# A change to a kernel

A Trainium2 kernel in Tile. Each change is traced through the code before it is run; then its result is given, and at the end why.

## The inputs

From the reference program:

~~~python
D_MODEL = 1024
BATCH = 1
SEQ = 512
DEPTH = 1
N_META = 16
CHUNK = 128
ROPE_BASE = 10000.0
EPS = 1e-6
MLA_HEADS = 8
MLA_Q_LORA = 384
MLA_KV_LORA = 256
MLA_NOPE = 64
MLA_ROPE = 32
MLA_V = 64
MLA_QK = MLA_NOPE + MLA_ROPE
RET_HEADS = 8
RET_DK = 64
RET_DV = 128
PEER_HEADS = 8
PEER_NKEYS = 128
PEER_EXPERTS = PEER_NKEYS * PEER_NKEYS
PEER_DQ = 128
PEER_TOPK = 16
PEER_BLOCK = 256
IN_SIZES = (MLA_Q_LORA, MLA_KV_LORA, MLA_ROPE, RET_HEADS * RET_DK, RET_HEADS * RET_DK,
            RET_HEADS * RET_DV, RET_HEADS * RET_DV, D_MODEL, D_MODEL)
IN_WIDTH = sum(IN_SIZES)
POOL_WINDOWS = (2, 4, 8, 16)
POOL_GROUPS = len(POOL_WINDOWS)
POOL_WIDTH = D_MODEL // 2
POOL_GW = POOL_WIDTH // POOL_GROUPS
N_HEADS = 16
HEAD_DIM = 64
N_KV_GROUPS = 2
HPG = N_HEADS // N_KV_GROUPS
NSA_WIDTH = N_HEADS * HEAD_DIM
KV_WIDTH = N_KV_GROUPS * HEAD_DIM
CMP_LEN = 32
CMP_STRIDE = 16
CMP_HIDDEN = 256
SEL_BLOCK = 64
N_SEL = 16
WINDOW = 512
Q_BLOCK = 64
SEL_BONUS = 1e4
NEG_INF = -1e30
def setup_inputs(seed=0):
    out = dict(first_inputs(seed))
    for name, value in second_inputs(seed + 1).items():
        if name != "x":
            out[name + "_2"] = value
    return out
def setup_inputs(seed=0):
    import zlib
    import numpy as np
    out = dict(_drawn_inputs(seed))
    spreads = {}
    factors = {'g_q_lora': 7.112,
     'g_kv_lora': 6.195,
     'g_qk_q': 7.521,
     'g_qk_k': 6.839,
     'g_ret_gn': 24.659,
     'pe_k_2': 57.013,
     'pe_v_2': 36.078,
     'g_ffn': 7.332,
     'norm_mix_2': 7.263,
     'pool_scale_2': 4.249,
     'w_ck1_2': 5.246,
     'w_ck2_2': 5.031,
     'norm_mlp_2': 3.056}
    for name, (base, spread) in spreads.items():
        noise = np.random.default_rng([zlib.crc32(name.encode()), seed]).standard_normal(out[name].shape)
        drawn = base * np.exp(spread * noise) if base else spread * noise
        out[name] = __import__('jax').numpy.asarray(drawn.astype(out[name].dtype))
    for name, factor in factors.items():
        out[name] = (out[name] * factor).astype(out[name].dtype)
    return out
~~~

## The kernel

This version passes the check below. Parts that the changes do not touch are left out, as marked.

~~~python
import math
from contextlib import ExitStack
import numpy as np
import concourse.bass as bass
import concourse.tile as tile
from concourse import mybir
F32 = mybir.dt.float32
F32R = mybir.dt.float32r
U32 = mybir.dt.uint32
I32 = mybir.dt.int32
AF = mybir.ActivationFunctionType
OP = mybir.AluOpType
AX = mybir.AxisListType
P = 128
T = 512
M = 16
L = T + M
NT = T // P
D = 1024
KD = D // P
EPS = 1e-6
NEG = -1e30
GT = 3
TD = 3 * P
TB = 16
NTB = TD // TB
SLOT = 8 * L
def _chunks(w, width):
    k, n = w.shape
    a = w.reshape(k // P, P, n // width, width).transpose(2, 1, 0, 3)
    return np.ascontiguousarray(a).reshape(n // width, P, (k // P) * width)
def _cols(v):
    return np.ascontiguousarray(np.asarray(v).reshape(-1, P).T)
def _rope_tab(pos, half, base=10000.0):
    inv = (np.float32(base) ** (-np.arange(half, dtype=np.float32) / np.float32(half))).astype(np.float32)
    ang = pos.astype(np.float32)[:, None] * inv[None, :]
    return np.cos(ang).astype(np.float32), np.sin(ang).astype(np.float32)
def _constants():
    f = np.float32
    ident = np.eye(P, dtype=f)
# ... lines 41 to 83 left out
C_ID, C_MASK, C_TRI, C_ONE, C_IOTA, C_INV, C_END = 0, 128, 640, 768, 772, 900, 1220
K_INV, K_CMP = 0, 64
# ... lines 86 to 140 left out
G_MIX, G_QL, G_KVL, G_FFN, G_MIX2, G_MLP2, G_FIN, G_POOL = 0, 8, 11, 13, 21, 29, 37, 45
def build(tc, A, OUT, tap=None):
    nc = tc.nc
    es = ExitStack()
    V, S, G, TE = nc.vector, nc.scalar, nc.gpsimd, nc.tensor
    if tap is None:
        tap = lambda *a: None
    def pool(name, bufs=1, stack=es, **kw):
        if kw.get("space") != bass.MemoryType.DRAM:
            kw["reuse_waits"] = "tile"
        return stack.enter_context(tc.tile_pool(name=name, bufs=bufs, **kw))
    cp = pool("cst")
    dp = pool("dram", space=bass.MemoryType.DRAM)
    banks = {}
    def psum(tag, n, stack):
        banks[tag] = (pool("psum" + tag, stack=stack, space=bass.MemoryType.PSUM), n)
    def bank(tag, name):
        p, n = banks[tag]
        return p.tile([P, 512], F32, name=name, tag=tag, bufs=n)
    def mmps(name="mm"):
        return bank("mm", name)
    def tpps(name="tp"):
        return bank("tp", name)
    cst = cp.tile([P, C_IOTA], F32, name="cstt")
    nc.sync.dma_start(cst, A["cst"][:, :C_IOTA])
    gcol = cp.tile([P, 49], F32, name="gcolt")
    nc.sync.dma_start(gcol, A["gcol"])
    eps = cp.tile([P, 1], F32, name="epst")
    V.memset(eps, EPS)
    ident = cst[:, C_ID:C_ID + P]
    ones = cst[:, C_ONE:C_ONE + 1]
    flip = [0]
    def split(src, hi, lo, lo_eng=None):
        S.copy(hi, src)
        (lo_eng or V).tensor_tensor(lo, src, hi.bitcast(F32), op=OP.subtract)
    wts = {}
    def weight_pool(stack, words=2048, tag="w", bufs=2):
        wts[tag] = (pool("wts" + tag, stack=stack), words, bufs)
    def weights(ap, n, lo_pool=3, tag="w"):
        wp, words, bufs = wts[tag]
        raw = wp.tile([P, words], F32, name=tag + "r", bufs=bufs)
        nc.sync.dma_start(raw[:, :n], ap)
        hi = wp.tile([P, words], F32R, name=tag + "h", bufs=2)
        lo = wp.tile([P, words], F32R, name=tag + "l", bufs=2)
        flip[0] += 1
        if isinstance(lo_pool, int):
            lo_pool = V if flip[0] % lo_pool else G
        split(raw[:, :n], hi[:, :n], lo[:, :n], lo_pool)
        return hi, lo
    def kview(pair, kt, width):
        return tuple([t[:, k * width:(k + 1) * width] for k in range(kt)] for t in pair)
    def wfm(name, c, kt=KD, width=P, c0=0):
        n = kt * width
        return kview(weights(A[name][c][:, c0:c0 + n], n, 2), kt, width)
    def mm3(out, l, r, first, last):
        (lh, ll), (rh, rl) = l, r
        TE.matmul(out, lh, rh, start=first, stop=False)
        TE.matmul(out, lh, rl, start=False, stop=False)
        TE.matmul(out, ll, rh, start=False, stop=last)
    def fm(out, w, act, c0, t0, n, kt=KD):
        for i, (a, b) in enumerate(((0, 0), (0, 1), (1, 0))):
            for k in range(kt):
                TE.matmul(out, w[a][k][:, c0:c0 + P], act[b][k][:, t0:t0 + n],
                          start=i == 0 and k == 0, stop=i == 2 and k == kt - 1)
    def tm(out, w, act, c0, n, t0, m, kt=KD):
        for i, (a, b) in enumerate(((0, 0), (1, 0), (0, 1))):
            for k in range(kt):
                TE.matmul(out, act[a][k][:, t0:t0 + m], w[b][k][:, c0:c0 + n],
                          start=i == 0 and k == 0, stop=i == 2 and k == kt - 1)
    def toks(n):
        return [(t, t * P, min(P, n - t * P)) for t in range((n + P - 1) // P)]
    def rstd_cols(sqs, n, width, out):
        ps = tpps(name="ssq")
        for t, t0, m in toks(n):
            for k, s in enumerate(sqs):
                TE.matmul(ps[:m, t:t + 1], s[:, t0:t0 + m], ones, start=k == 0, stop=k == len(sqs) - 1)
        for a, b, m in ((0, NT, P),) + (((NT, NT + 1, M),) if n > T else ()):
            S.activation(out[:m, a:b], ps[:m, a:b], AF.Sqrt, scale=1.0 / width, bias=eps[:m])
            V.reciprocal(out[:m, a:b], out[:m, a:b])
    def ks(t):
        return [t[:, k] for k in range(t.shape[1])]
    class Squares:
        def __init__(self, tp, n):
            self.tp, self.n, self.acc = tp, n, None
        def add(self, x, eng=None):
            q = two(self.tp, "sq")[:, :self.n]
            S.activation(q, x, AF.Square)
            if self.acc is None:
                self.acc = q
            else:
                (eng or G).tensor_tensor(self.acc, self.acc, q, op=OP.add)
        def row(self):
            n = self.n
            col = cp.tile([P, 8], F32, name="ncol", bufs=2)
            rstd_cols([self.acc], n, D, col)
            row = two(self.tp, "row")
            ps = tpps(name="nb")
            for t, t0, m in toks(T):
                TE.matmul(ps[:, t0:t0 + m], col[:m, t:t + 1].to_broadcast([m, P]), ident, start=True, stop=True)
            S.copy(row[:, :T], ps)
            if n > T:
                ps = tpps(name="nb")
                TE.matmul(ps[:, :M], col[:M, NT:NT + 1].to_broadcast([M, P]), ident[:M, :M], start=True, stop=True)
                S.copy(row[:, T:n], ps[:, :M])
            return row[:, :n]
    def norm_fm(src, sqs, g0, put):
        row = sqs.row()
        for k in range(KD):
            xn = two(sqs.tp, "xn")[:, :sqs.n]
            V.scalar_tensor_tensor(xn, src[k][:, :sqs.n], gcol[:, g0 + k:g0 + k + 1], row, op0=OP.mult, op1=OP.mult)
            put(k, xn)
    def put_split(hi, lo):
        def f(k, x):
            split(x, hi[k], lo[k], G if k % 3 == 2 else V)
        return f
    def rope_op(dst, src, c, sn, sp, shape, tp, add=None):
        m, h, w = shape
        hf = w // 2
        a = tp.tile([P, max(h, 4) * w if h > 1 else w], F32, name=f"ropea{h}", bufs=2)
        b = tp.tile([P, max(h, 4) * w if h > 1 else w], F32, name=f"ropeb{h}", bufs=2)
        a = a[:m, :h * w].rearrange("p (h d) -> p h d", h=h)
        b = b[:m, :h * w].rearrange("p (h d) -> p h d", h=h)
        if len(c) == 1:
            V.tensor_tensor(a, src, c[0], op=OP.mult)
        else:
            V.tensor_tensor(a[:, :, :hf], src[:, :, :hf], c[0], op=OP.mult)
            V.tensor_tensor(a[:, :, hf:], src[:, :, hf:], c[1], op=OP.mult)
        V.tensor_tensor(b[:, :, :hf], src[:, :, hf:], sn, op=OP.mult)
        V.tensor_tensor(b[:, :, hf:], src[:, :, :hf], sp, op=OP.mult)
        (add or G).tensor_tensor(dst, a, b, op=OP.add)
    def rope_tab(rope, off, w, m, h):
        hf = w // 2
        c = rope[:m, off:off + w][:, None, :].to_broadcast([m, h, w])
        sn = rope[:m, off + w:off + w + hf][:, None, :].to_broadcast([m, h, hf])
        sp = rope[:m, off + w + hf:off + 2 * w][:, None, :].to_broadcast([m, h, hf])
        return (c,), sn, sp
    def big(pool_, name, dt=F32, words=SLOT):
        return pool_.tile([P, words], dt, name=name, tag="s")
    def two(tp, name="t2", dt=F32):
        return tp.tile([P, L], dt, name=name, tag="t2")
    xp = pool("xhalf")
    def halves(name, tag, dt=F32):
        h = [xp.tile([P, 4, L], dt, name=name, tag=tag, bufs=2) for _ in range(2)]
        return h, [h[k // 4][:, k % 4] for k in range(KD)]
    hd = dp.tile([KD, P, T], F32, name="hd")
# ... lines 286 to 292 left out
    sp_ = pool("slots", bufs=10, stack=st)
    t2 = pool("mtwo", bufs=7, stack=st)
    sm_ = pool("msmall", stack=st)
    stm = ExitStack()
    tp = pool("mtmp", stack=stm)
    def half_slot(name, dt=F32):
        return sp_.tile([P, 4, L], dt, name=name, tag="h")
    def flat(t, n):
        return t.rearrange("p k t -> p (k t)")[:, :n]
    def mtwo(name="m2"):
        return tp.tile([P, L], F32, name=name, tag="m2", bufs=7)
    tap("norm1")
    src = A["hT"].rearrange("p (k t) -> p k t", k=KD)
    _, h1 = halves("h1", "xa")
    sqs = Squares(t2, L)
    for k in range(KD):
        nc.sync.dma_start(h1[k], src[:, k])
        sqs.add(h1[k], V if k % 2 else G)
    hn = (ks(hp.tile([P, KD, L], F32R, name="hnh")), halves("hnl", "xb", F32R)[1])
    rope = tp.tile([P, 320], F32, name="ropet")
    nc.sync.dma_start(rope, A["rope"][:, :320])
    gqk = tp.tile([P, 192], F32, name="gqkt")
    nc.sync.dma_start(gqk, A["gqk"].to_broadcast([P, 192]))
    norm_fm(h1, sqs, G_MIX, put_split(*hn))
    tap("latent")
    PIECES = ((0, L // 2), (L // 2, L))
    def latent(c, wname, kt, g0, n, pieces, rst):
        sq = []
        for k in range(kt):
            w = wfm(wname, k)
            s = mtwo()
            for a, b in pieces:
                ps = mmps()
                fm(ps[:, :b - a], w, hn, 0, a, b - a)
                g = gcol[:, g0 + k:g0 + k + 1]
                S.activation(c[0][k][:, a:b], ps[:, :b - a], AF.Copy, scale=g)
                V.scalar_tensor_tensor(c[1][k][:, a:b], ps[:, :b - a], g, c[0][k][:, a:b].bitcast(F32),
                                       op0=OP.mult, op1=OP.subtract)
                S.activation(s[:, a:b], ps[:, :b - a], AF.Square)
            sq.append(s)
        rstd_cols(sq, n, kt * P, rst)
        return c
    rq = tp.tile([P, 8], F32, name="rq")
    rkv = tp.tile([P, 8], F32, name="rkv")
    cq = latent(tuple(ks(half_slot(n, F32R)) for n in ("cqh", "cql")), "w_cq", 3, G_QL, T, ((0, T),), rq)
    c = ks(half_slot("ckv", F32R))
    ckv = latent((c[:2], c[2:]), "w_ckv", 2, G_KVL, L, PIECES, rkv)
    wkp = wfm("w_kpe", 0, width=32)
    kpe = tp.tile([P, 5, 32], F32, name="kpe")
    ssp = tp.tile([P, 8], F32, name="ssp")
    x = mtwo()
    for a, b in PIECES:
        ps = mmps()
        for k in range(KD):
            mm3(ps[:32, :b - a], (wkp[0][k], wkp[1][k]), (hn[0][k][:, a:b], hn[1][k][:, a:b]), k == 0, k == KD - 1)
        S.copy(x[:32, a:b], ps[:32, :b - a])
    pt = tpps(name="kpp")
    for t, t0, m in toks(L):
        TE.transpose(pt[:m, t * 32:(t + 1) * 32], x[:32, t0:t0 + m], ident[:32, :32])
    for t0, t1, m in ((0, NT, P), (NT, NT + 1, M)):
        h = t1 - t0
        pv = pt[:m, t0 * 32:t1 * 32].rearrange("p (t d) -> p t d", t=h)
        x = mtwo()
        xv = [x[:m, b * P:b * P + h * 32].rearrange("p (t d) -> p t d", t=h) for b in range(2)]
        S.activation(xv[0], pv, AF.Square)
        V.tensor_reduce(ssp[:m, t0:t1], xv[0], axis=AX.X, op=OP.add)
        V.tensor_tensor(xv[1], pv, gqk[:m, None, 160:192].to_broadcast([m, h, 32]), op=OP.mult)
# ... lines 360 to 362 left out
    ssq = tp.tile([P, NT, 8], F32, name="ssqq")
    sc = tp.tile([P, NT, 8], F32, name="scq")
    r2 = tp.tile([P, NT], F32, name="r2")
    V.tensor_tensor(r2, rq[:, :NT], rq[:, :NT], op=OP.mult)
    vm = tp.tile([P, 512], F32, name="vm")
    G.memset(vm, 0.0)
    qT, kT = [], []
    def mla_q(c):
# ... lines 371 to 373 left out
        for t, t0, m in toks(T):
# ... lines 375 to 383 left out
            x = tp.tile([P, 4, 32], F32, name="qx", bufs=2)
# ... lines 385 to 392 left out
        S.activation(z, z, AF.Sqrt, scale=1.0 / 96, bias=eps)
# ... lines 394 to 396 left out
    def mla_kv(c, va):
        w = wfm("w_ukv", c, 2, 512)
        kT.append(half_slot("kT"))
        for t, t0, m in toks(L):
# ... lines 401 to 414 left out
            rk = tp.tile([P, 4], F32, name="rk", bufs=2)[:m]
# ... lines 416 to 434 left out
    ktm = half_slot("rkt")[:, :, :T]
    def fm_pieces(w, pieces):
        x = two(t2)
        for a, b in pieces:
            ps = mmps()
            fm(ps[:, :b - a], w, hn, 0, a, b - a)
            S.copy(x[:, a:b], ps[:, :b - a])
        return x
    def ret_rope(x, j, n):
        C, Sn, xs = two(t2), two(t2), two(t2)
        nc.sync.dma_start(C[:, :n], A["ret"][j][:, :n])
        nc.sync.dma_start(Sn[:, :n], A["ret"][j][:, L:L + n])
        for b in range(4):
            nc.scalar.dma_start(xs[b * 32:b * 32 + 32, :n], x[(b ^ 1) * 32:(b ^ 1) * 32 + 32, :n])
        V.tensor_tensor(C[:, :n], x[:, :n], C[:, :n], op=OP.mult)
        V.tensor_tensor(xs[:, :n], xs[:, :n], Sn[:, :n], op=OP.mult)
        return C, xs
    def ret_k(j):
        r, xs = ret_rope(fm_pieces(wfm("w_rk", j), PIECES), j, L)
        G.tensor_tensor(kf[:, j], r, xs, op=OP.add)
        pt = mmps()
        for t, t0, m in ((0, 0, P), (1, P, P), (2, 2 * P, P), (3, T, M)):
            TE.transpose(pt[:m, t * P:(t + 1) * P], kf[:, j, t0:t0 + m], ident)
        V.tensor_copy(ktm[:, :3, j * P:(j + 1) * P], pt[:, :3 * P].rearrange("p (t c) -> p t c", t=3))
        V.tensor_copy(ktm[:M, 3, j * P:(j + 1) * P], pt[:M, 3 * P:])
    def ret_q(j):
        r, xs = ret_rope(fm_pieces(wfm("w_rq", j), ((0, T),)), 4 + j, T)
        for b in range(2):
            h = slice(b * 64, b * 64 + 64)
            (V if b else G).tensor_tensor(qz[2 * j + b][h, :T], r[h, :T], xs[h, :T], op=OP.add)
# ... lines 465 to 475 left out
    for j in range(2):
        pms.append(tp.tile([P, 8, M], F32, name=f"pm{j}"))
# ... lines 478 to 481 left out
    def mla_attend(i, c):
        n, t0 = (i + 1) * P, i * P
        mx = tp.tile([P, 3, 4], F32, name="mx", bufs=2)
        sm = tp.tile([P, 4], F32, name="sm", bufs=2)
# ... lines 486 to 515 left out
        pt = tpps()
        TE.transpose(pt[:, :P], pm.rearrange("p h k -> p (h k)"), ident)
        pT = tp.tile([P, T], F32, name="pT", bufs=2)
# ... lines 519 to 522 left out
        for j in range(i + 1):
# ... lines 524 to 526 left out
            pT = tp.tile([P, T], F32, name="pT", bufs=2)
# ... lines 528 to 541 left out
    def state():
        return sm_.tile([P, 4, P], F32, name="wst", bufs=2)
    wst = state()
    for h in range(8):
        x = fm_pieces(wfm("w_rv", h), PIECES)
        pt = tpps()
# ... lines 548 to 552 left out
        pt = tpps()
        TE.transpose(pt[:M, :P], x[:, T:L], ident)
        vmt = sm_.tile([M, P], F32, name="vmt", bufs=2)
# ... lines 556 to 564 left out
    ggn = sm_.tile([P, 8], F32, name="ggn")
    nc.sync.dma_start(ggn, A["ggn"])
    V.tensor_scalar(ggn, ggn, 0.5, None, op0=OP.mult)
    yrh = [half_slot("yrh", F32R) for _ in range(2)]
    yrl = yp_.tile([P, KD, T], F32R, name="yrl")
    yr = ([x for h in yrh for x in ks(h[:, :, :T])], ks(yrl))
    def ret_chunk(t):
        nonlocal wst
        t0 = t * P
        for jj in range(2):
# ... lines 575 to 578 left out
            sT = yp_.tile([P, 4, P], F32, name="sT", bufs=2)
# ... lines 580 to 587 left out
            st6 = sm_.tile([P, 4, 6], F32, name="st6", bufs=2)
            mv = sm_.tile([P, 4, 2], F32, name="mv", bufs=2)
# ... lines 590 to 592 left out
            rs = sm_.tile([P, 2, 4], F32, name="rs", bufs=2)
# ... lines 594 to 596 left out
            y = yp_.tile([P, 4, P], F32, name="ry", bufs=2)
# ... lines 598 to 607 left out
            z = yp_.tile([P, 4, P], F32, name="yz", bufs=2)
            V.tensor_tensor(z, pt.rearrange("p (h t) -> p h t", h=4), gg[jj][:, :, t0:t0 + P], op=OP.mult)
            split(z, yrh[jj][:, :, t0:t0 + P], yrl[:, 4 * jj:4 * jj + 4, t0:t0 + P], G)
        if t + 1 < NT:
            po = bank("o", "kv")
            for h in range(8):
                b = h % 2 * 64
                TE.matmul(po[b:b + 64, h // 2 * P:(h // 2 + 1) * P], ktm[:, t, h * 64:(h + 1) * 64],
                          rv[t // 2][:, t % 2, h * P:(h + 1) * P], start=True, stop=True)
            w = state()
            V.tensor_tensor(w, po.rearrange("p (j e) -> p j e", j=4), wst, op=OP.add)
            wst = w
    for h in range(8):
        w = wfm("w_rg", h)
        ps = mmps()
        fm(ps, w, hn, 0, 0, T)
        th, z = two(t2), two(t2)
        S.activation(th[:, :T], ps, AF.Tanh, scale=0.5)
        S.activation(z[:, :T], ps, AF.Copy, scale=ggn[:, h:h + 1])
        V.scalar_tensor_tensor(gg[h // 4][:, h % 4, :T], th[:, :T], 1.0, z[:, :T], op0=OP.add, op1=OP.mult)
    for t in range(NT):
        ret_chunk(t)
    tap("merge1")
    def gate(name, c):
        w = wfm(name, c)
        ps = mmps()
        fm(ps, w, hn, 0, 0, T)
        x = two(t2)[:, :T]
        S.activation(x, ps, AF.Tanh, scale=0.5)
        return x
    def gated(name, c, act, kt, x):
        w = wfm(name, c, kt)
        ps = mmps()
        fm(ps, w, act, 0, 0, T, kt)
        V.scalar_tensor_tensor(x, x, 1.0, ps, op0=OP.add, op1=OP.mult)
    def merged(a, b, mg, d):
        G.tensor_tensor(a, a, b, op=OP.add)
        S.activation(mg[0][d], a, AF.Copy, scale=0.5)
        V.scalar_tensor_tensor(mg[1][d], a, 0.5, mg[0][d].bitcast(F32), op0=OP.mult, op1=OP.subtract)
    mg = tuple([x for _ in range(2) for x in ks(half_slot(n, F32R)[:, :, :T])] for n in ("mgh", "mgl"))
    for c in range(KD):
        x = gate("w_za", c)
        gated("w_mla", c, oT, 4, x)
        y = gate("w_zr", c)
        gated("w_ret", c, yr, KD, y)
        merged(x, y, mg, c)
    sty.close()
    _, h1 = halves("h1", "xa")
    for k in range(KD):
        nc.sync.dma_start(h1[k][:, :T], src[:, k, :T])
    qst = ExitStack()
    qp = pool("ntwo", bufs=7, stack=qst, side="right")
    sqs = Squares(qp, T)
    for k in range(KD):
        w = wfm("w_mix", k)
        ps = mmps()
        fm(ps, w, mg, 0, 0, T)
        V.tensor_tensor(h1[k][:, :T], ps, h1[k][:, :T], op=OP.add)
        sqs.add(h1[k][:, :T], V if k == KD - 1 else G)
        nc.sync.dma_start(hd[k], h1[k][:, :T])
    st.close()
    tap("pnorm")
    st = ExitStack()
    psum("pu", 2, st)
    sts = ExitStack()
    psum("mm", 4, sts)
    psum("tp", 2, sts)
    tp = pool("ptmp", stack=st)
    weight_pool(st, 1024, "u")
    xg = tp.tile([P, D], F32, name="xg", tag="xg")
    xs = tuple([x[:, :T] for x in halves("xf", tag, F32R)[1]] for tag in ("xb", "xa"))
    def put(k, x):
        split(x, xs[0][k], xs[1][k], G if k % 3 == 2 else V)
        pt = tpps()
        TE.transpose(pt[:, :P], x[:, GT * P:(GT + 1) * P], ident)
        S.copy(xg[:, k * P:(k + 1) * P], pt[:, :P])
    norm_fm(h1, sqs, G_FFN, put)
    qst.close()
    stn = ExitStack()
    tn = pool("ntmp2", stack=stn)
    iota = tp.tile([P, P], F32, name="iota")
    nc.sync.dma_start(iota, A["cst"][:, C_IOTA:C_INV])
    tap("pq")
    keys = tn.tile([P, 2, P], F32, name="keyst")
    G.memset(keys, 0.0)
    for b in range(2):
        nc.sync.dma_start(keys[b * 64:b * 64 + 64, b], A["keys"][b * 64:b * 64 + 64])
    pq = tn.tile([P, 8, T], F32, name="pq")
    def queries(j):
        w = kview(weights(A["w_pq"][j], KD * P, tag="u"), KD, P)
        ps = mmps()
        fm(ps, w, xs, 0, 0, T)
        S.copy(pq[:, j], ps)
    def top16(vals, idx, src, scratch):
        V.max(vals[:, 0:8], src)
        V.max_index(idx[:, 0:8], vals[:, 0:8], src)
        V.match_replace(scratch, vals[:, 0:8], src, -3e38)
        V.max(vals[:, 8:16], scratch)
        V.max_index(idx[:, 8:16], vals[:, 8:16], scratch)
    AHEAD = 42
    acts, done_u = {}, []
    def front(e):
        u = kview(weights(A["u_T"][e], D, G, "u"), KD, P)
        ps = bank("pu", "pu")
        fm(ps[:, :TD], u, xs, 0, 0, TD)
        acts[e] = tp.tile([P, TD], F32, name="act", bufs=AHEAD + 2)
        S.activation(acts[e], ps[:, :TD], AF.Gelu)
        done_u.append(e)
    ag = tp.tile([P, 128], F32, name="ag")
    yg = []
    def gather(src, k):
        r = tg.tile([P, D], F32, name="row", bufs=4)
        G.indirect_dma_start(out=r, out_offset=None, in_=src,
                             in_offset=bass.IndirectOffsetOnAxis(ap=eg[:, k:k + 1], axis=0))
        return r
    def g_u(k):
        r = gather(A["u_rows"], k)
        V.scalar_tensor_tensor(r, r, 1.0, xg, op0=OP.mult, op1=OP.mult, accum_out=ag[:, k:k + 1])
        if k == 127:
            S.activation(ag, ag, AF.Gelu)
            V.tensor_tensor(ag, ag, gg, op=OP.mult)
    def g_v(k):
        r = gather(A["v_rows"], k)
        if k == 0:
            yg.append(tp.tile([P, D], F32, name="yg", tag="xg"))
            V.tensor_scalar(yg[0], r, ag[:, 0:1], None, op0=OP.mult)
        else:
            V.scalar_tensor_tensor(yg[0], r, ag[:, k:k + 1], yg[0], op0=OP.mult, op1=OP.add)
    tap("topk")
    gd = dp.tile([NTB, P, P * TB], F32, name="gates")
    eg = tp.tile([P, 128], I32, name="eg")
    gg = tp.tile([P, 128], F32, name="gg")
    tops, picks = {}, {}
    def topkeys(t, heads):
        if t not in tops:
            tops[t] = (tn.tile([P, 2, 8, 16], F32, name="tval", bufs=2), tn.tile([P, 2, 8, 16], U32, name="tidx", bufs=2))
        val, idx = tops[t]
        for h0 in heads[::2]:
            ps = mmps()
            for h in (h0, h0 + 1):
                TE.matmul(ps[:, (h - h0) * 256:(h - h0 + 1) * 256], pq[:, h, t * P:(t + 1) * P],
                          keys.rearrange("p b k -> p (b k)"), start=True, stop=True)
            for h in (h0, h0 + 1):
                for b in range(2):
                    sc_ = tn.tile([P, P], F32, name="tscr", tag="tscr", bufs=2)
                    j = 2 * (h - h0) + b
                    top16(val[:, b, h], idx[:, b, h], ps[:, j * P:(j + 1) * P], sc_)
                    yield
    def topk(t):
        val, idx = tops[t]
        cand = tn.tile([P, 8, 80], F32, name="cand", bufs=1)
# ... lines 759 to 763 left out
        sel = tn.tile([P, 8, 16], F32, name="sel", bufs=1)
        pos = tn.tile([P, 8, 16], U32, name="pos", bufs=1)
        for h in range(8):
            sc_ = tn.tile([P, P], F32, name="tscr", tag="tscr", bufs=2)
            top16(sel[:, h], pos[:, h], cand[:, h], sc_[:, :80])
            yield
        gate = tn.tile([P, 8, 16], F32, name="gate", bufs=1)
        V.tensor_tensor(gate, sel, sel[:, :, 0:1].to_broadcast([P, 8, 16]), op=OP.subtract)
        S.activation(gate, gate, AF.Exp)
        gs = tn.tile([P, 8], F32, name="gs", bufs=1)
        V.tensor_reduce(gs, gate, axis=AX.X, op=OP.add)
# ... lines 775 to 778 left out
        row = tn.tile([P, 128], U32, name="prow", tag="tscr", bufs=2)
        col = tn.tile([P, 128], U32, name="pcol", tag="tscr", bufs=2)
        V.tensor_single_scalar(row, pu, 3, op=OP.logical_shift_right)
        V.tensor_single_scalar(col, pu, 7, op=OP.bitwise_and)
        af = tn.tile([P, 128], F32, name="af", bufs=1)
        bf = tn.tile([P, 128], F32, name="bf", bufs=1)
        x = tn.tile([P, 128], F32, name="rk1", bufs=1)
        V.scalar_tensor_tensor(x, row, 9.0, col, op0=OP.is_equal, op1=OP.mult)
        V.tensor_scalar(af, row, 1.0, 0.0, op0=OP.subtract, op1=OP.max)
        V.tensor_tensor(af, af, x, op=OP.add)
        V.tensor_scalar(bf, row, 1.0, 8.0, op0=OP.is_equal, op1=OP.mult)
        V.tensor_tensor(x, col, x, op=OP.subtract)
        V.tensor_tensor(bf, bf, x, op=OP.add)
        yield
        idf = tn.tile([P, 2, 128], F32, name="idf", bufs=1)
        V.tensor_copy(idf, idx.rearrange("p b h j -> p b (h j)"))
        ef = tn.tile([P, 2, 128], F32, name="ef", bufs=1)
        for b, rk_ in ((0, af), (1, bf)):
            iv = idf[:, b].rearrange("p (h r) -> p h r", h=8)
            for c in range(2):
                r_ = rk_[:, 64 * c:64 * c + 64, None]
                oh = tn.tile([P, 64, 16], F32, name="oh", bufs=2)
# ... lines 801 to 807 left out
                yield
        if t == GT:
            V.scalar_tensor_tensor(ef[:, 0], ef[:, 0], float(P), ef[:, 1], op0=OP.mult, op1=OP.add)
            V.tensor_copy(eg, ef[:, 0])
            V.tensor_copy(gg, gate.rearrange("p h j -> p (h j)"))
            return
        pt = tpps()
        TE.transpose(pt[:, 0:P], ef[:, 0], ident)
        TE.transpose(pt[:, P:2 * P], ef[:, 1], ident)
        TE.transpose(pt[:, 2 * P:3 * P], gate.rearrange("p h j -> p (h j)"), ident)
        eT = tn.tile([P, 3, P], F32, name="eT", bufs=2)
        V.tensor_copy(eT, pt[:, :3 * P].rearrange("p (a t) -> p a t", a=3))
        picks[t] = eT
    def spread(t):
        NPL = (0, 0, 2)[t]
        t0, eT = t * P, picks[t]
        for b0 in range(0, P, TB):
            stg = tn.tile([P, P, TB], F32, name="stg", bufs=2)
            for q0 in range(0, TB, 4):
                a1 = tn.tile([P, 2, 4, P], F32, name="oh12", bufs=4)
# ... lines 828 to 832 left out
                for q in range(NPL, 4):
                    S.activation(a1[:, 1, q], a1[:, 1, q], AF.Copy, scale=eT[:, 2, b0 + q0 + q:b0 + q0 + q + 1])
                ps = mmps()
                for q in range(4):
                    TE.matmul(ps[:, q * P:(q + 1) * P], a1[:, 1, q], a1[:, 0, q], start=True, stop=True)
                S.copy(stg[:, :, q0:q0 + 4], ps.rearrange("p (q e) -> p e q", q=4))
                yield
            nc.sync.dma_start(gd[(t0 + b0) // TB], stg.rearrange("p e t -> p (e t)"))
    order = (0, 1, 2, GT)
    for c in range(2):
        for j in range(4):
            queries(4 * c + j)
        for _ in topkeys(0, range(4 * c, 4 * c + 4)):
            pass
    def chain(*g):
        for x in g:
            yield from x
    PACE, LEAD = 5.2, 10
    steps = [0]
    def step():
        steps[0] += 1
        while len(done_u) < AHEAD and len(done_u) * PACE < steps[0] + LEAD:
            front(len(done_u))
    def beside(a, na, b, nb):
        j = 0
        for i, _ in enumerate(a):
            step()
            while j * na < (i + 1) * nb:
                j += 1
                if next(b, b) is not b:
                    step()
        for _ in b:
            step()
    beside(topk(0), 23, topkeys(1, range(8)), 16)
    for t in range(3):
        beside(spread(t), 32, chain(topk(t + 1), topkeys(t + 2, range(8)) if t < 2 else iter(())), 39 if t < 2 else 40)
    tap("eg", eg), tap("gg", gg)
    tap("ahead")
    todo = [(g_u, k) for k in range(128)] + [(g_v, k) for k in range(128)]
    while len(done_u) < AHEAD:
        front(len(done_u))
    stn.close()
    sts.close()
    tap("dense")
    weight_pool(st, 1024, "v")
    tg = pool("gtmp", stack=st)
    psum("py", 6, st)
    py = [bank("py", f"py{j}") for j in range(6)]
    NE = 8
    def back(e):
        v = weights(A["v_rows"][e * P:(e + 1) * P], D, V, "v")
        if e % NE == 0:
            back.g = tg.tile([P, NTB, NE * TB], F32, name="gin", bufs=2)
# ... lines 886 to 889 left out
        ah = tg.tile([P, TD], F32R, name="ah", bufs=2)
        al = tg.tile([P, TD], F32R, name="al", bufs=2)
        split(a, ah, al)
        for i, (x, w) in enumerate(((ah, v[0]), (ah, v[1]), (al, v[0]))):
            for t in range(3):
                for d in range(2):
                    TE.matmul(py[2 * t + d], x[:, t * P:(t + 1) * P], w[:, d * 512:(d + 1) * 512],
                              start=e == 0 and i == 0, stop=e == P - 1 and i == 2)
    ngather, G0 = len(todo), 12
    with tc.manual_schedule(engines={mybir.EngineType.Pool}):
        for e in range(P):
            u1 = AHEAD + (e + 1) * (P - AHEAD) // P
            while len(done_u) < u1:
                front(len(done_u))
            back(e)
            while len(todo) > min(ngather, (P - 1 - e) * ngather // (P - G0)):
                f, k = todo.pop(0)
                f(k)
    tap("pback")
    hh, h1 = halves("h2", "xb")
    for k in range(KD):
        nc.sync.dma_start(h1[k][:, :T], hd[k])
    for t in range(NT):
        for d in range(2):
            if t == GT:
                yv = yg[0][:, d * 512:(d + 1) * 512]
            else:
                yv = tp.tile([P, 512], F32, name="ysb", bufs=1)
                (S.copy if d else V.tensor_copy)(yv, py[2 * t + d])
            pt = bank("pu", "pt")
            for j in range(4):
                TE.transpose(pt[:, j * P:(j + 1) * P], yv[:, j * P:(j + 1) * P], ident)
            hv = hh[d][:, :, t * P:(t + 1) * P]
            V.tensor_tensor(hv, pt.rearrange("p (k t) -> p k t", k=4), hv, op=OP.add)
    st.close()
    qst = ExitStack()
    qp = pool("ntwo", bufs=4, stack=qst, side="right")
    sqs = Squares(qp, T)
    for k in range(KD):
        sqs.add(h1[k][:, :T], V if k % 2 else G)
    tap("n2")
    st = ExitStack()
    psum("mm", 2, st)
    psum("s", 3, st)
    psum("tp", 2, st)
    psum("o", 1, st)
    weight_pool(st, D)
    hp = pool("hslot", stack=st)
    sp_ = pool("slots2", bufs=6, stack=st)
    t2 = pool("atwo", bufs=5, stack=st)
    kp = pool("keys2", stack=st)
    cst2 = kp.tile([P, C_END - C_INV], F32, name="cst2")
    nc.sync.dma_start(cst2, A["cst"][:, C_INV:])
    gts = kp.tile([P, NT, 48], F32, name="gts")
    K0, KC, KS, KW = 0, P, P + 32, P + 32 + T
    stk = ExitStack()
    def half_slot(name, dt=F32):
        return sp_.tile([P, 4, T], dt, name=name, tag="h")
    hn = (ks(hp.tile([P, KD, T], F32R, name="h2h")), [x[:, :T] for x in halves("h2l", "xa", F32R)[1]])
    norm_fm(h1, sqs, G_MIX2, put_split(*hn))
    qst.close()
    tap("kv2")
    rt2 = kp.tile([P, 2, T], F32, name="rt2")
    nc.sync.dma_start(rt2, A["rope2"].rearrange("p (a t) -> p a t", a=2))
    KH = kp.tile([P, 2, KW + T], F32R, name="KH")
    KL = kp.tile([P, 2, KW + T], F32R, name="KL")
    vt = kp.tile([P, NT, 2, 2, 64], F32, name="vt")
    vcb = kp.tile([P, 2, 2, P], F32, name="vcb")
    kt = pool("keytmp", stack=stk)
    def rope_fm(ps):
        x, xs, r = two(t2), two(t2), two(t2)
        S.copy(x[:, :T], ps)
        for b in range(4):
            nc.scalar.dma_start(xs[b * 32:b * 32 + 32, :T], x[(b ^ 1) * 32:(b ^ 1) * 32 + 32, :T])
        V.tensor_tensor(r[:, :T], ps, rt2[:, 0], op=OP.mult)
        V.tensor_tensor(xs[:, :T], xs[:, :T], rt2[:, 1], op=OP.mult)
        G.tensor_tensor(r[:, :T], r[:, :T], xs[:, :T], op=OP.add)
        return r[:, :T]
    xx = sp_.tile([P, 2, 16, 64], F32, name="xx", tag="h")
    G.memset(xx, 0.0)
    rcmp = kt.tile([P, 128], F32, name="rcmp")
    nc.sync.dma_start(rcmp, A["rope"][:, 320:])
    pe = kt.tile([P, 64], F32, name="pet")
    nc.sync.dma_start(pe, A["pe"])
    w2 = kt.tile([P, 256], F32, name="w2")
    nc.sync.dma_start(w2, A["w_c2"])
    w1 = []
    for x in range(2):
        w = wfm("w_kvc", x)
        ps = mmps()
# ... lines 980 to 989 left out
        for hf in range(2):
            w = sp_.tile([P, 8, 256], F32, name="wc1", tag="h")
# ... lines 992 to 995 left out
        ps = mmps()
# ... lines 997 to 1006 left out
        ps = mmps()
# ... lines 1008 to 1010 left out
        pt = tpps()
# ... lines 1012 to 1017 left out
    ps = mmps()
# ... lines 1019 to 1022 left out
    V.tensor_scalar(x, x, 1.0, 0.5, op0=OP.add, op1=OP.mult)
    pt = tpps()
# ... lines 1025 to 1028 left out
    ps = bank("s", "hid")
# ... lines 1030 to 1034 left out
    pt = tpps()
# ... lines 1036 to 1044 left out
    kd = kt.tile([64, 2, 64], F32, name="kd")
    rope_op(kd[:, 0:1], pc[:64, None, :64], *rope_tab(rcmp, 0, 64, 64, 1), (64, 1, 64), kt)
    V.tensor_copy(kd[:, 1], kd[:, 0])
    pt = tpps()
# ... lines 1049 to 1055 left out
    SC = 64.0 ** -0.5
# ... lines 1057 to 1061 left out
    def queries(g):
        Q = [half_slot("q2", F32R) for _ in range(2)]
        for c in range(4):
            w = wfm("w_q", 4 * g + c)
            ps = mmps()
            fm(ps, w, hn, 0, 0, T)
            r = rope_fm(ps)
            for b in range(2):
                q = Q[c // 2][:, 2 * (c % 2) + b]
                x, y = slice(b * 64, b * 64 + 64), slice(64 - b * 64, 128 - b * 64)
                S.copy(q[x], r[x])
                V.tensor_tensor(q[y], r[x], q[x].bitcast(F32), op=OP.subtract)
        return Q
    def attend(i, g, c, Q, yh, yl):
        n, t0 = (i + 1) * P, i * P
        cs = ap_.tile([P, 4, 32], F32, name="cs", bufs=2)
        mx = ap_.tile([P, 4, 2, 2], F32, name="mx2", bufs=2)
        sm = ap_.tile([P, 3, 4], F32, name="sm2", bufs=2)
        mc = ap_.tile([P, 4], F32, name="mc", bufs=2)
# ... lines 1081 to 1083 left out
        def score(out, a, k0, m):
            q = Q[c][:, a, t0:t0 + P]
            TE.matmul(out, q, KH[:, g, k0:k0 + m], start=True, stop=False)
            TE.matmul(out, q, KL[:, g, k0:k0 + m], start=False, stop=True)
# ... lines 1088 to 1093 left out
        for a in range(4):
# ... lines 1095 to 1109 left out
            for br in range(2):
                s = ap_.tile([P, T], F32, name="s2", bufs=8)
# ... lines 1112 to 1119 left out
        V.tensor_reduce(mc, cs, axis=AX.X, op=OP.max)
        G.tensor_tensor(cs, cs, mc[:, :, None].to_broadcast([P, 4, 32]), op=OP.subtract)
        S.activation(cs, cs, AF.Exp, scale=SC)
# ... lines 1123 to 1137 left out
        pt = tpps()
        TE.transpose(pt[:, :P], cs.rearrange("p a k -> p (a k)"), ident)
        pT = ap_.tile([P, T], F32, name="pT", bufs=4)
# ... lines 1141 to 1143 left out
        for br in range(2):
            for j in range(i + 1):
# ... lines 1146 to 1148 left out
                pT = ap_.tile([P, T], F32, name="pT", bufs=4)
# ... lines 1150 to 1156 left out
    for g in range(2):
        tap("q2")
        Q = queries(g)
# ... lines 1160 to 1165 left out
        ysl[1].extend(ks(yl))
    tap("pool2")
    wpl = two(t2)
    nc.sync.dma_start(wpl[:, :512], A["w_pool"])
    yps = hp.tile([P, KD, T], F32R, name="yps")
    yp = (ks(yps[:, :4]), ks(yps[:, 4:]))
    for g in range(4):
        w = wfm("w_u", g)
        ps = mmps()
        fm(ps, w, hn, 0, 0, T)
        u = two(t2)[:, :T]
        S.copy(u, ps)
        cur = u
        for e in range(g + 1):
            sft = 1 << e
            nx = two(t2)[:, :T]
            G.tensor_copy(nx[:, :sft], cur[:, :sft])
            V.tensor_tensor(nx[:, sft:], cur[:, sft:], cur[:, :T - sft], op=OP.add)
            cur = nx
        d = two(t2)[:, :T]
        V.scalar_tensor_tensor(d[:, 16:], cur[:, 16:], 1.0 / (2 << g), u[:, 16:], op0=OP.mult, op1=OP.subtract)
        V.tensor_tensor(d[:, :16], cur[:, :16], cst2[:, K_INV + 16 * g:K_INV + 16 * g + 16], op=OP.mult)
        V.tensor_tensor(d[:, :16], d[:, :16], u[:, :16], op=OP.subtract)
        ps = mmps()
        TE.matmul(ps, wpl[:, g * P:(g + 1) * P], d, start=True, stop=True)
        gg_ = gcol[:, G_POOL + g:G_POOL + g + 1]
        S.activation(yp[0][g], ps, AF.Copy, scale=gg_)
        V.scalar_tensor_tensor(yp[1][g], ps, gg_, yp[0][g].bitcast(F32), op0=OP.mult, op1=OP.subtract)
    tap("merge2")
    sta.close()
    qst = ExitStack()
    qp = pool("ntwo", bufs=4, stack=qst, side="right")
    mgp = pool("merged", stack=st, side="right")
    mg = (ks(mgp.tile([P, KD, T], F32R, name="m2h")), ks(half_slot("m2l", F32R)) + ks(half_slot("m2l", F32R)))
    for c in range(KD):
        x = gate("w_gm", c)
        gated("w_pp", c, yp, 4, x)
        y = gate("w_gm", KD + c)
        gated("w_pn", c, ysl, KD, y)
        merged(x, y, mg, c)
    sqs = Squares(qp, T)
    for k in range(KD):
        w = wfm("w_out2", k)
        ps = mmps()
        fm(ps, w, mg, 0, 0, T)
        V.tensor_tensor(h1[k][:, :T], ps, h1[k][:, :T], op=OP.add)
        sqs.add(h1[k][:, :T], V if k == KD - 1 else G)
    st.close()
    tap("ff")
    st = ExitStack()
    psum("mm", 6, st)
    psum("tp", 2, st)
    weight_pool(st)
    sp_ = pool("slots3", bufs=5, stack=st)
    def slot(name, dt=F32):
        return big(sp_, name, dt, KD * T).rearrange("p (k t) -> p k t", k=KD)
    t2 = pool("ftwo", bufs=5, stack=st)
    hn = (ks(slot("h3h", F32R)), [x[:, :T] for x in halves("h3l", "xa", F32R)[1]])
    norm_fm(h1, sqs, G_MLP2, put_split(*hn))
    sqs = Squares(qp, T)
    for b in range(4):
        f = tuple(ks(slot(n, F32R)) for n in ("fh", "fl"))
        for c in range(4):
            w = kview(weights(A["w_f1"][4 * b + c], KD * 256), KD, 256)
            for j in range(2):
                ps = mmps()
                fm(ps, w, hn, j * P, 0, T)
                r = two(t2)[:, :T]
                S.activation(r, ps, AF.Relu)
                V.tensor_tensor(r, r, r, op=OP.mult)
                split(r, f[0][2 * c + j], f[1][2 * c + j])
        for c in range(4):
            w = kview(weights(A["w_f2"][4 * b + c], KD * 256), KD, 256)
            for j in range(2):
                ps = mmps()
                fm(ps, w, f, j * P, 0, T)
                k = 2 * c + j
                V.tensor_tensor(h1[k][:, :T], ps, h1[k][:, :T], op=OP.add)
                if b == 3:
                    sqs.add(h1[k][:, :T], V if k == KD - 1 else G)
    tap("fin")
    outv = OUT.rearrange("p (k t) -> p k t", k=KD)
    def put_out(k, x):
        nc.sync.dma_start(outv[:, k], x)
    norm_fm(h1, sqs, G_FIN, put_out)
    qst.close()
    st.close()
    es.close()
def kernel(**inputs):
    import concourse.bacc as _bacc
    import concourse.tile as _tile
    from concourse import mybir as _mybir
    from concourse.bass_utils import run_bass_kernel_spmd as _run
    nc = _bacc.Bacc("TRN2", target_bir_lowering=False, num_devices=1)
    arrays, aps = {}, {}
    for name, a in _layout(inputs).items():
        arrays[f"in_{name}_dram"] = a
        aps[name] = nc.dram_tensor(f"in_{name}_dram", a.shape, _mybir.dt.from_np(a.dtype), kind="ExternalInput").ap()
    out = nc.dram_tensor("out_0_dram", (P, KD * T), F32, kind="ExternalOutput").ap()
# ... lines 1265 to 1270 left out
~~~

## The check

Each version is built for the chip and then run in the instruction-level simulator with its race detector on. The run must end, and the outputs must be finite and agree with the reference within bounds. A version can fail by a data race, a semaphore race, a deadlock, NaN or inf, wrong values, a read of memory that it has not written, or a refusal by the build. The simulator fills memory that was never written with NaN and refuses most reads of bytes that still belong to an earlier tile. Tile gives a tile its slot at its first write; tiles of one tag take their slots in the order in which the code first writes them, while other ready work may be reordered; a deadlock over slots is found when the kernel is built.

## Change 1, to the kernel above

~~~diff
--- before.py
+++ after.py
@@ -209,50 +209,81 @@
                           start=i == 0 and k == 0, stop=i == 2 and k == kt - 1)
     def toks(n):
         return [(t, t * P, min(P, n - t * P)) for t in range((n + P - 1) // P)]
-    def rstd_cols(sqs, n, width, out):
+    def rstd_cols(sqs, n, width, out, first=0):
         ps = tpps(name="ssq")
-        for t, t0, m in toks(n):
+        tiles = [x for x in toks(n) if x[1] >= first]
+        for t, t0, m in tiles:
             for k, s in enumerate(sqs):
                 TE.matmul(ps[:m, t:t + 1], s[:, t0:t0 + m], ones, start=k == 0, stop=k == len(sqs) - 1)
-        for a, b, m in ((0, NT, P),) + (((NT, NT + 1, M),) if n > T else ()):
+        for a, b, m in ((tiles[0][0], min(tiles[-1][0] + 1, NT), P),) + (((NT, NT + 1, M),) if n > T else ()):
             S.activation(out[:m, a:b], ps[:m, a:b], AF.Sqrt, scale=1.0 / width, bias=eps[:m])
             V.reciprocal(out[:m, a:b], out[:m, a:b])
     def ks(t):
         return [t[:, k] for k in range(t.shape[1])]
+    HALVES = ((0, T // 2), (T // 2, T))
     class Squares:
         def __init__(self, tp, n):
-            self.tp, self.n, self.acc = tp, n, None
-        def add(self, x, eng=None):
-            q = two(self.tp, "sq")[:, :self.n]
-            S.activation(q, x, AF.Square)
-            if self.acc is None:
-                self.acc = q
+            self.tp, self.n, self.q, self.last = tp, n, [], None
+            self.col = cp.tile([P, 8], F32, name="ncol", bufs=2)
+            self.rows = None
+        def add(self, x, eng=None, a=0, b=None, last=False):
+            b = b or self.n
+            if a == 0 and (last or not self.q):
+                self.q.append(two(self.tp, "sq"))
+            if last or len(self.q) == 1 and self.rows is None:
+                q = self.q[-1]
+                self.rows = b
             else:
-                (eng or G).tensor_tensor(self.acc, self.acc, q, op=OP.add)
-        def row(self):
-            n = self.n
-            col = cp.tile([P, 8], F32, name="ncol", bufs=2)
-            rstd_cols([self.acc], n, D, col)
-            row = two(self.tp, "row")
+                q = two(self.tp, "sq")
+            S.activation(q[:, a:b], x[:, a:b], AF.Square)
+            if q is not self.q[-1]:
+                (eng or G).tensor_tensor(self.q[0][:, a:b], self.q[0][:, a:b], q[:, a:b], op=OP.add)
+        def row(self, out, a, b):
+            rstd_cols(self.q, b, D, self.col, a)
             ps = tpps(name="nb")
-            for t, t0, m in toks(T):
-                TE.matmul(ps[:, t0:t0 + m], col[:m, t:t + 1].to_broadcast([m, P]), ident, start=True, stop=True)
-            S.copy(row[:, :T], ps)
-            if n > T:
+            for t, t0, m in toks(min(b, T)):
+                if t0 >= a:
+                    TE.matmul(ps[:, t0:t0 + m], self.col[:m, t:t + 1].to_broadcast([m, P]), ident, start=True, stop=True)
+            S.copy(out[:, a:min(b, T)], ps[:, a:min(b, T)])
+            if b > T:
                 ps = tpps(name="nb")
-                TE.matmul(ps[:, :M], col[:M, NT:NT + 1].to_broadcast([M, P]), ident[:M, :M], start=True, stop=True)
-                S.copy(row[:, T:n], ps[:, :M])
-            return row[:, :n]
-    def norm_fm(src, sqs, g0, put):
-        row = sqs.row()
-        for k in range(KD):
-            xn = two(sqs.tp, "xn")[:, :sqs.n]
-            V.scalar_tensor_tensor(xn, src[k][:, :sqs.n], gcol[:, g0 + k:g0 + k + 1], row, op0=OP.mult, op1=OP.mult)
-            put(k, xn)
+                TE.matmul(ps[:, :M], self.col[:M, NT:NT + 1].to_broadcast([M, P]), ident[:M, :M], start=True, stop=True)
+                S.copy(out[:, T:b], ps[:, :M])
+    def norm_fm(src, sqs, g0, put, pieces=HALVES):
+        row = two(sqs.tp, "row")
+        for a, b in pieces:
+            sqs.row(row, a, b)
+            for k in range(KD):
+                xn = two(sqs.tp, "xn")
+                V.scalar_tensor_tensor(xn[:, a:b], src[k][:, a:b], gcol[:, g0 + k:g0 + k + 1], row[:, a:b],
+                                       op0=OP.mult, op1=OP.mult)
+                put(k, xn, a, b)
     def put_split(hi, lo):
-        def f(k, x):
-            split(x, hi[k], lo[k], G if k % 3 == 2 else V)
+        def f(k, x, a, b):
+            split(x[:, a:b], hi[k][:, a:b], lo[k][:, a:b], G if k % 3 == 2 else V)
         return f
+    def by_halves(jobs):
+        def run(act):
+            ps = [mmps() for _ in jobs]
+            for a, b in HALVES:
+                for p, (w, c0, done) in zip(ps, jobs):
+                    fm(p[:, a:b], w, act, c0, a, b - a)
+                    done(p, a, b)
+        return run
+    def residual(get, act, sqs):
+        def done(k):
+            def f(ps, a, b):
+                V.tensor_tensor(h1[k][:, a:b], ps[:, a:b], h1[k][:, a:b], op=OP.add)
+                if sqs:
+                    sqs.add(h1[k], V if k > KD - 3 else G, a, b, k == KD - 1)
+            return f
+        for k in range(KD - 2 if sqs else KD):
+            w, c0 = get(k)
+            ps = mmps()
+            fm(ps, w, act, c0, 0, T)
+            done(k)(ps, 0, T)
+        if sqs:
+            by_halves([(*get(k), done(k)) for k in (KD - 2, KD - 1)])(act)
     def rope_op(dst, src, c, sn, sp, shape, tp, add=None):
         m, h, w = shape
         hf = w // 2
@@ -313,7 +344,7 @@
     nc.sync.dma_start(rope, A["rope"][:, :320])
     gqk = tp.tile([P, 192], F32, name="gqkt")
     nc.sync.dma_start(gqk, A["gqk"].to_broadcast([P, 192]))
-    norm_fm(h1, sqs, G_MIX, put_split(*hn))
+    norm_fm(h1, sqs, G_MIX, put_split(*hn), ((0, L),))
     tap("latent")
     PIECES = ((0, L // 2), (L // 2, L))
     def latent(c, wname, kt, g0, n, pieces, rst):
@@ -652,21 +683,26 @@
         gated("w_ret", c, yr, KD, y)
         merged(x, y, mg, c)
     sty.close()
-    _, h1 = halves("h1", "xa")
+    h1 = [x for _ in range(2) for x in ks(half_slot("h1"))]
     for k in range(KD):
         nc.sync.dma_start(h1[k][:, :T], src[:, k, :T])
     qst = ExitStack()
     qp = pool("ntwo", bufs=7, stack=qst, side="right")
     sqs = Squares(qp, T)
+    residual(lambda k: (wfm("w_mix", k), 0), mg, sqs)
     for k in range(KD):
-        w = wfm("w_mix", k)
-        ps = mmps()
-        fm(ps, w, mg, 0, 0, T)
-        V.tensor_tensor(h1[k][:, :T], ps, h1[k][:, :T], op=OP.add)
-        sqs.add(h1[k][:, :T], V if k == KD - 1 else G)
         nc.sync.dma_start(hd[k], h1[k][:, :T])
+    tap("pnorm")
+    xs = tuple([x[:, :T] for x in halves("xf", tag, F32R)[1]] for tag in ("xb", "xa"))
+    xq = qp.tile([P, D], F32, name="xq", bufs=1)
+    def put(k, x, a, b):
+        split(x[:, a:b], xs[0][k][:, a:b], xs[1][k][:, a:b], G if k % 3 == 2 else V)
+        if a <= GT * P < b:
+            pt = tpps()
+            TE.transpose(pt[:, :P], x[:, GT * P:(GT + 1) * P], ident)
+            S.copy(xq[:, k * P:(k + 1) * P], pt[:, :P])
+    norm_fm(h1, sqs, G_FFN, put)
     st.close()
-    tap("pnorm")
     st = ExitStack()
     psum("pu", 2, st)
     sts = ExitStack()
@@ -675,13 +711,7 @@
     tp = pool("ptmp", stack=st)
     weight_pool(st, 1024, "u")
     xg = tp.tile([P, D], F32, name="xg", tag="xg")
-    xs = tuple([x[:, :T] for x in halves("xf", tag, F32R)[1]] for tag in ("xb", "xa"))
-    def put(k, x):
-        split(x, xs[0][k], xs[1][k], G if k % 3 == 2 else V)
-        pt = tpps()
-        TE.transpose(pt[:, :P], x[:, GT * P:(GT + 1) * P], ident)
-        S.copy(xg[:, k * P:(k + 1) * P], pt[:, :P])
-    norm_fm(h1, sqs, G_FFN, put)
+    S.copy(xg, xq)
     qst.close()
     stn = ExitStack()
     tn = pool("ntmp2", stack=stn)
@@ -693,11 +723,11 @@
     for b in range(2):
         nc.sync.dma_start(keys[b * 64:b * 64 + 64, b], A["keys"][b * 64:b * 64 + 64])
     pq = tn.tile([P, 8, T], F32, name="pq")
-    def queries(j):
-        w = kview(weights(A["w_pq"][j], KD * P, tag="u"), KD, P)
-        ps = mmps()
-        fm(ps, w, xs, 0, 0, T)
-        S.copy(pq[:, j], ps)
+    def queries(*js):
+        def done(j):
+            return lambda ps, a, b: S.copy(pq[:, j, a:b], ps[:, a:b])
+        jobs = [(kview(weights(A["w_pq"][j], KD * P, tag="u"), KD, P), 0, done(j)) for j in js]
+        by_halves(jobs)(xs)
     def top16(vals, idx, src, scratch):
         V.max(vals[:, 0:8], src)
         V.max_index(idx[:, 0:8], vals[:, 0:8], src)
@@ -840,8 +870,8 @@
             nc.sync.dma_start(gd[(t0 + b0) // TB], stg.rearrange("p e t -> p (e t)"))
     order = (0, 1, 2, GT)
     for c in range(2):
-        for j in range(4):
-            queries(4 * c + j)
+        for j in range(0, 4, 2):
+            queries(4 * c + j, 4 * c + j + 1)
         for _ in topkeys(0, range(4 * c, 4 * c + 4)):
             pass
     def chain(*g):
@@ -926,7 +956,7 @@
     qp = pool("ntwo", bufs=4, stack=qst, side="right")
     sqs = Squares(qp, T)
     for k in range(KD):
-        sqs.add(h1[k][:, :T], V if k % 2 else G)
+        sqs.add(h1[k], V if k % 2 else G, last=k == KD - 1)
     tap("n2")
     st = ExitStack()
     psum("mm", 2, st)
@@ -1204,12 +1234,7 @@
         gated("w_pn", c, ysl, KD, y)
         merged(x, y, mg, c)
     sqs = Squares(qp, T)
-    for k in range(KD):
-        w = wfm("w_out2", k)
-        ps = mmps()
-        fm(ps, w, mg, 0, 0, T)
-        V.tensor_tensor(h1[k][:, :T], ps, h1[k][:, :T], op=OP.add)
-        sqs.add(h1[k][:, :T], V if k == KD - 1 else G)
+    residual(lambda k: (wfm("w_out2", k), 0), mg, sqs)
     st.close()
     tap("ff")
     st = ExitStack()
@@ -1223,30 +1248,34 @@
     hn = (ks(slot("h3h", F32R)), [x[:, :T] for x in halves("h3l", "xa", F32R)[1]])
     norm_fm(h1, sqs, G_MLP2, put_split(*hn))
     sqs = Squares(qp, T)
+    def f1_done(f, i):
+        def g(ps, a, b):
+            r = two(t2)
+            S.activation(r[:, a:b], ps[:, a:b], AF.Relu)
+            V.tensor_tensor(r[:, a:b], r[:, a:b], r[:, a:b], op=OP.mult)
+            split(r[:, a:b], f[0][i][:, a:b], f[1][i][:, a:b])
+        return g
     for b in range(4):
         f = tuple(ks(slot(n, F32R)) for n in ("fh", "fl"))
         for c in range(4):
             w = kview(weights(A["w_f1"][4 * b + c], KD * 256), KD, 256)
-            for j in range(2):
-                ps = mmps()
-                fm(ps, w, hn, j * P, 0, T)
-                r = two(t2)[:, :T]
-                S.activation(r, ps, AF.Relu)
-                V.tensor_tensor(r, r, r, op=OP.mult)
-                split(r, f[0][2 * c + j], f[1][2 * c + j])
-        for c in range(4):
-            w = kview(weights(A["w_f2"][4 * b + c], KD * 256), KD, 256)
-            for j in range(2):
-                ps = mmps()
-                fm(ps, w, f, j * P, 0, T)
-                k = 2 * c + j
-                V.tensor_tensor(h1[k][:, :T], ps, h1[k][:, :T], op=OP.add)
-                if b == 3:
-                    sqs.add(h1[k][:, :T], V if k == KD - 1 else G)
+            if b == c == 0:
+                by_halves([(w, j * P, f1_done(f, j)) for j in range(2)])(hn)
+            else:
+                for j in range(2):
+                    ps = mmps()
+                    fm(ps, w, hn, j * P, 0, T)
+                    f1_done(f, 2 * c + j)(ps, 0, T)
+        w2 = {}
+        def get(k):
+            if k % 2 == 0:
+                w2[0] = kview(weights(A["w_f2"][4 * b + k // 2], KD * 256), KD, 256)
+            return w2[0], k % 2 * P
+        residual(get, f, sqs if b == 3 else None)
     tap("fin")
     outv = OUT.rearrange("p (k t) -> p k t", k=KD)
-    def put_out(k, x):
-        nc.sync.dma_start(outv[:, k], x)
+    def put_out(k, x, a, b):
+        nc.sync.dma_start(outv[:, k, a:b], x[:, a:b])
     norm_fm(h1, sqs, G_FIN, put_out)
     qst.close()
     st.close()
~~~

### Trace

1. Hunks in order.
- `rstd_cols` gets `first`, filters its tiles and narrows the column range: a "tp" bank and `out` columns.
- `Squares`: a list `q` of up to two accumulators on tag "t2", `col` ("ncol", bufs 2) made in `__init__`; `row` fills columns a:b of a given tile.
- `norm_fm` loops over pieces; `put_split` takes a, b.
- `by_halves` puts two column halves in one "mm" bank per job; `residual` wraps projection, residual add and squares.
- norm1 uses the single piece (0, L).
- Mix: `h1` moves from "xa" to two "h" slots; `xs`, `put`, `norm_fm` move ahead of `st.close()`; new tile `xq` in `qp`, copied to `xg`.
- `queries` handles two chunks.
- n2 passes `last`; out2 uses `residual`.
- FF uses `f1_done`, `get`, `residual`; `put_out` writes halves.

2. `Squares.add`, norm1. k=0: `self.q` is empty, one tile is appended, `rows` is None, so q0 is written over 0:528 and `rows = 528`. k=1..7: `last` is False, a fresh "sq" is written and added into `q[0][:, a:b]`. One accumulator results, and `q is not self.q[-1]` skips only k=0.

3. `Squares.add` through `residual`. k=0 makes q0; k=1..5 use temporaries. Then `by_halves` runs k=6 on (0,256): a temporary, since `rows` is 512; `self.q[-1]` is still q0, so the add happens. k=7 on (0,256): `a == 0 and last` appends q1 and squares into it. k=6 on (256,512): could this be taken for q1? `last` is False and `len(self.q)` is 2, so it is a fresh tile, added into q0[256:512]. k=7 on (256,512): no append, q1[256:512] written. Both accumulators are complete over 0:512.

4. n2 loop: `last=k == KD - 1` with a=0, b=512 appends q1 at k=7. Complete likewise.

5. `rstd_cols`. Half 0: n=256, tiles 0 and 1, range (0, 2). Half 1: n=512, first=256, tiles 2 and 3, range (2, 4). norm1: tiles 0..4, range (0, min(5,4)) plus (4,5) on 16 partitions. The `latent` calls keep their old ranges. In the fresh bank only columns 2 and 3 are written in half 1, and only those are read. Each column's group over q0 and q1 opens with `start=k == 0` and closes before the next column, so no two open groups share a bank.

6. `row`. Half 1: `toks(512)` filtered by `t0 >= 256` writes ps[:, 256:512]; the copy takes that range. `col` columns 2 and 3 were just produced. norm1 also writes row[:, 512:528] before row[:, 0:528] is read. No unwritten byte.

7. "t2" slots with bufs=4. During half 0 of G_MIX2, G_MLP2 and G_FIN, q0, q1 and row are live, because half 1 still reads all three. One slot remains for `xn`. Does that lock? Each `xn` is written, split (or stored by DMA) and released without needing a later one; a single slot serves the eight in turn. A strict ring is excluded by the passing code, whose accumulator stays live over eight temporaries in this same pool of 4. In `residual`, q0, q1 and a temporary or two make at most 4; each temporary ends at its add. Closed.

8. `by_halves` and PSUM. p0 half 0, p1 half 0, p0 half 1, p1 half 1. Half 1's `start` clears the bits of the whole bank, and the Trainium skill's PSUM page says bits are cleared, not data. Half 0's accumulation has already ended and never resumes. The page also warns of bank collisions: `done(p, 0, 256)` reads the bank that half 1's matmuls will write. Tile serializes same-bank accesses by two engines, and the read is traced first, so it is ordered. Two "mm" banks must be live together: n2 has 2, ptmp's phase 4, FF 6. The stage-1 count is in left-out lines and is not guessed.

9. Weights held by two jobs: hi, lo and raw each have bufs=2. For k=6 and 7 two pairs are live, and chunk 5's pair frees after its own matmuls. `queries` holds two "u" pairs, and `front` starts afterwards. In FF, `get(6)` loads and `get(7)` returns the same `w2[0]` with c0=128. The name `w2` once held a kv2 tile, but its printed use precedes and the dict is rebuilt per b. `get` is called within its own b.

10. Mix `h1` in "h" slots. At that point `half_slot` is still the [P,4,L] version on 10 slots. mg takes 4 and h1 takes 2; any slot still held by attention or retention data frees after reads in the merge loop, which never wait for h1. First writes of mg's second halves (c=4) precede the h1 loads in code order. No slot cycle appears. Only :T is loaded and only :T is read.

11. `xs` on "xb" and "xa". "xb" held `hnl`, last read by the gates; "xa" held norm1's h1, read only by norm1, and after it the `rq` tiles, last read in `ret_chunk`. With h1 now outside "xa", half 0 of `put` needs no slot that half 1 still reads. This is what the piecewise order required, and the move supplies it.

12. `put` and `xq`. a ≤ 384 < b holds only for (256, 512), where x[:, 384:512] has just been written. Eight copies fill all 1024 columns of `xq`; `S.copy(xg, xq)` precedes `qst.close()`. Both are SBUF, legal for ScalarE. The tp bank used is stage 1's, still open until the later `st.close()`.

13. Space: `xq` adds 4096 bytes to qp's 14784, giving 18880. The full stage-1 total cannot be formed from printed lines; sty's printed tiles alone (yrl 16384, sT, ry and yz 4096 each, 28672 in all) were closed just before. Beside ptmp, roughly 136 KB on the left plus 19 KB stays far below 208 KiB.

14. Lifetimes: `hd` stores read h1 before st closes, and h1 is not written again; later tiles on its bytes wait for its users, also with `reuse_waits` set to "tile". "ncol" bufs 2: a new Squares writes its col at its row, after the older ones are read.

15. FF and output. `f1_done` writes f[0][i][:, a:b] in halves for i=0,1 at b=c=0, and whole for the rest, covering 0..7. `residual` with sqs None adds all eight. `done` and `lambda` bind j and k through arguments, so no late binding. `put_out` stores disjoint column ranges covering 512.

16. Weighing: no fault is found in the printed lines. The riskiest access is half 1's matmul into a bank whose first half is being read; it is closed by `done(p, a, b)` being traced before the next `fm` and by same-bank serialization. Residual doubt lies in the unseen stage-1 bank count and space. A pass is forecast.

Verdict before the run: it passes the check (chance of passing: 85 in 100).

### Result

The version passed the check.

## Why change 1 passed

A near version deadlocked:

~~~text
DeadlockException: Deadlock detected!
Tile xf_4829 (needed by I-4846, InstTensorTensor from kernel.py::175) is waiting for a slot of tag 'xa' of pool 'xhalf' (bufs=2); all of that tag's slots are held by h1_4448, h1_4449.
Tile xn_4867 (needed by I-4868, InstTensorScalarPtr from kernel.py::258) is waiting for a slot of tag 't2' of pool 'ntwo' (bufs=7); all of that tag's slots are held by row_4831, xn_4843, xn_4847, xn_4851, xn_4855, xn_4859, xn_4863.
Tile h2_16766 (needed by I-16768, InstDMACopy from kernel.py::939) is waiting for a slot of tag 'xb' of pool 'xhalf' (bufs=2); all of that tag's slots are held by xf_4827, xf_4828.
[cut]
~~~

From that version to this one:

~~~diff
--- before.py
+++ after.py
@@ -684,5 +684,5 @@
         merged(x, y, mg, c)
     sty.close()
-    _, h1 = halves("h1", "xa")
+    h1 = [x for _ in range(2) for x in ks(half_slot("h1"))]
     for k in range(KD):
         nc.sync.dma_start(h1[k][:, :T], src[:, k, :T])
@@ -693,6 +693,15 @@
     for k in range(KD):
         nc.sync.dma_start(hd[k], h1[k][:, :T])
+    tap("pnorm")
+    xs = tuple([x[:, :T] for x in halves("xf", tag, F32R)[1]] for tag in ("xb", "xa"))
+    xq = qp.tile([P, D], F32, name="xq", bufs=1)
+    def put(k, x, a, b):
+        split(x[:, a:b], xs[0][k][:, a:b], xs[1][k][:, a:b], G if k % 3 == 2 else V)
+        if a <= GT * P < b:
+            pt = tpps()
+            TE.transpose(pt[:, :P], x[:, GT * P:(GT + 1) * P], ident)
+            S.copy(xq[:, k * P:(k + 1) * P], pt[:, :P])
+    norm_fm(h1, sqs, G_FFN, put)
     st.close()
-    tap("pnorm")
     st = ExitStack()
     psum("pu", 2, st)
@@ -703,12 +712,5 @@
     weight_pool(st, 1024, "u")
     xg = tp.tile([P, D], F32, name="xg", tag="xg")
-    xs = tuple([x[:, :T] for x in halves("xf", tag, F32R)[1]] for tag in ("xb", "xa"))
-    def put(k, x, a, b):
-        split(x[:, a:b], xs[0][k][:, a:b], xs[1][k][:, a:b], G if k % 3 == 2 else V)
-        if a <= GT * P < b:
-            pt = tpps()
-            TE.transpose(pt[:, :P], x[:, GT * P:(GT + 1) * P], ident)
-            S.copy(xg[:, k * P:(k + 1) * P], pt[:, :P])
-    norm_fm(h1, sqs, G_FFN, put)
+    S.copy(xg, xq)
     qst.close()
     stn = ExitStack()
~~~

The place where this could most easily have broken is the norm that now runs in two column halves. `put` writes `xs[1]`, whose tiles take tag "xa" of `xhalf` (bufs=2), at the first `split`, while half 1 still has to read `src[k][:, a:b]`, that is h1.

In the near version h1 came from `_, h1 = halves("h1", "xa")`, so h1_4448 and h1_4449 held both "xa" slots. The first low-part subtract needed an "xa" slot for xf_4829. Half 1's reads of h1 come later and need `xn` tiles from "t2", whose seven slots were held by row_4831 and six `xn` tiles. Those `xn` tiles wait for their splits, likely behind the blocked subtract. The h2_16766 line is likely a consequence.

This version takes h1 from `half_slot("h1")`, tag "h" of the stage-1 pool, so the `rq` tiles, read for the last time in `ret_chunk`, are what "xa" gives up. Because that pool closes with `st.close()`, the norm moves before it, and `xq` in `qp` carries the transposed columns across to `S.copy(xg, xq)`. The rule comes from the stated check and the message: a tile gets its slot at its first write, and no slot comes free while a reader is still to run.

On a chip. No chip run of this version is shown, and a pass in the simulator leaves that open.

The trace in hindsight. The forecast was right. Step 11 decided it: with h1 outside "xa", "half 0 of `put` needs no slot that half 1 still reads", which is the cycle in the near version's message.

Step 3 says "Both accumulators are complete over 0:512", which recounts correctly: q0 takes k=0..6, q1 takes k=7.

Step 13's "yrl 16384, sT, ry and yz 4096 each, 28672 in all" recounts correctly: `sT`, `ry` and `yz` are [P, 4, P] in F32, 2048 bytes per partition, and bufs=2 makes 4096 each, so 16384 + 3 × 4096 = 28672.

Step 7 is false in "eight temporaries": `KD` is 8 and the first square is itself the accumulator, so the old accumulator stays live over seven. The point that the pool is not a strict ring of 4 still holds.

Step 8 left the stage-1 bank count open and step 13 the stage-1 space; the pass settles both for the build. Step 10 partly rested on unseen "h" holders; the pass settles that as well.

To carry over. When a norm over resident tiles is split into column pieces, check that the output tiles' tag does not share its slots with the source, since the first piece writes the outputs while later pieces still read the source.
